# A change to a kernel

A Trainium2 kernel in raw Bass. Each change is traced through the code before it is run; then its result is given, and at the end why.

## The inputs

From the reference program:

~~~python
D_MODEL = 1024
BATCH = 1
SEQ = 1024
DEPTH = 1
CHUNK = 64
D_MIX = D_MODEL
RWKV_HEADS = 8
RWKV_HEAD_DIM = 64
RWKV_WIDTH = RWKV_HEADS * RWKV_HEAD_DIM
DECAY_RANK = 64
A_RANK = 64
GATE_RANK = 128
GN_EPS = 64e-5
ATTN_HEADS = 8
ATTN_HEAD_DIM = 64
ATTN_WIDTH = ATTN_HEADS * ATTN_HEAD_DIM
IDX_HEADS = 8
IDX_DIM = 64
MAX_TOPK = 256
Q_BLOCK = 64
REL_BUCKETS = 32
REL_MAX_DISTANCE = 128
D_FF = 4 * D_MODEL
PLE_DIM = 256
NORM_EPS = 1e-6
LN_EPS = 1e-6
NEG_INF = -1e30
RWKV_SPLITS = (RWKV_WIDTH, DECAY_RANK, RWKV_WIDTH, RWKV_WIDTH, A_RANK, GATE_RANK)
RWKV_COLS = sum(RWKV_SPLITS)
DSA_SPLITS = (ATTN_WIDTH, ATTN_WIDTH, ATTN_WIDTH, IDX_HEADS * IDX_DIM, IDX_DIM, IDX_HEADS)
DSA_COLS = sum(DSA_SPLITS)
IN_COLS = RWKV_COLS + DSA_COLS
kernel_name = 'hybrid_rwkv7_dsa_stream_block'
_drawn_inputs = setup_inputs
def setup_inputs(seed: int = 0) -> dict:
    key = jax.random.key(seed)
    ks = iter(jax.random.split(key, 32))
    nrm = lambda shape, s: jax.random.normal(next(ks), shape, jnp.float32) * s
    gain = lambda shape: 1.0 + nrm(shape, 0.05)
    H, N = RWKV_HEADS, RWKV_HEAD_DIM
    return {
        'x': nrm((BATCH, SEQ, D_MODEL), 1.0),
        'p': nrm((DEPTH, BATCH, SEQ, PLE_DIM), 1.0),
        'w_in': nrm((DEPTH, D_MODEL, IN_COLS), D_MODEL ** -0.5),
        'shift_mu': jax.random.uniform(next(ks), (DEPTH, RWKV_COLS), jnp.float32),
        'rwkv_w0': nrm((DEPTH, RWKV_WIDTH), 1.0) - 1.0,
        'rwkv_w2': nrm((DEPTH, DECAY_RANK, RWKV_WIDTH), 0.5 * DECAY_RANK ** -0.5),
        'rwkv_a0': nrm((DEPTH, RWKV_WIDTH), 0.1),
        'rwkv_a2': nrm((DEPTH, A_RANK, RWKV_WIDTH), 0.5 * A_RANK ** -0.5),
        'rwkv_g2': nrm((DEPTH, GATE_RANK, RWKV_WIDTH), GATE_RANK ** -0.5),
        'rwkv_k_k': 0.85 + nrm((DEPTH, RWKV_WIDTH), 0.05),
        'rwkv_k_a': 1.0 + nrm((DEPTH, RWKV_WIDTH), 0.05),
        'rwkv_r_k': nrm((DEPTH, H, N), 0.1),
        'rwkv_ln_g': gain((DEPTH, RWKV_WIDTH)),
        'rwkv_ln_b': nrm((DEPTH, RWKV_WIDTH), 0.02),
        'idx_k_ln_g': gain((DEPTH, IDX_DIM)),
        'idx_k_ln_b': nrm((DEPTH, IDX_DIM), 0.02),
        'rel_bias': nrm((REL_BUCKETS, ATTN_HEADS), 0.5),
        'w_out': nrm((DEPTH, D_MIX, D_MODEL), D_MIX ** -0.5),
        'w_ffn1': nrm((DEPTH, D_MODEL, D_FF), D_MODEL ** -0.5),
        'w_ffn2': nrm((DEPTH, D_FF, D_MODEL), D_FF ** -0.5),
        'w_ple': nrm((DEPTH, PLE_DIM, D_MODEL), PLE_DIM ** -0.5),
        'w_ple_gate': nrm((DEPTH, D_MODEL, D_MODEL), D_MODEL ** -0.5),
        'norm_mix_pre': gain((DEPTH, D_MODEL)),
        'norm_mix_post': gain((DEPTH, D_MODEL)),
        'norm_ffn_pre': gain((DEPTH, D_MODEL)),
        'norm_ffn_post': gain((DEPTH, D_MODEL)),
        'norm_ple_pre': gain((DEPTH, D_MODEL)),
        'norm_ple_post': gain((DEPTH, D_MODEL)),
    }
def setup_inputs(seed=0):
    import zlib
    import numpy as np
    out = dict(_drawn_inputs(seed))
    spreads = {}
    factors = {'rwkv_k_k': 19.687,
     'rwkv_ln_b': 4.167,
     'idx_k_ln_g': 2.935,
     'idx_k_ln_b': 19.26,
     'norm_ple_pre': 5.697}
    for name, (base, spread) in spreads.items():
        noise = np.random.default_rng([zlib.crc32(name.encode()), seed]).standard_normal(out[name].shape)
        drawn = base * np.exp(spread * noise) if base else spread * noise
        out[name] = __import__('jax').numpy.asarray(drawn.astype(out[name].dtype))
    for name, factor in factors.items():
        out[name] = (out[name] * factor).astype(out[name].dtype)
    return out
~~~

## The kernel

This version passes the check below. Parts that the changes do not touch are left out, as marked.

~~~python
from contextlib import ExitStack
import numpy as np
import concourse.bass as bass
from concourse import mybir
from concourse.alu_op_type import AluOpType as ALU
F32 = mybir.dt.float32
F32R = mybir.dt.float32r
U32 = mybir.dt.uint32
I32 = mybir.dt.int32
ACT = mybir.ActivationFunctionType
P = 128
SEQ = 1024
D = 1024
KB = D // P
HALF = 512
# ... lines 16 to 18 left out
TILES = SEQ // P
CHUNK = 64
HEADS = 8
PAIRS = HEADS // 2
N = 64
# ... lines 24 to 35 left out
LEVELS = (1, 2, 4, 8, 16, 32)
# ... lines 37 to 47 left out
class Scope(ExitStack):
# ... lines 49 to 57 left out
    def pb(self, name, shape, dtype):
        return self.enter_context(self.nc.psum_tensor(f"{name}_{self.tag}", shape, dtype))
# ... lines 60 to 90 left out
    row, col = t[:, None] % CHUNK, np.arange(CHUNK)[None, :]
# ... lines 92 to 113 left out
class Norm:
    QS = HALF // P
    def __init__(self, nc, ctx, name, src, gain, common, by_block=False, added=False):
# ... lines 117 to 132 left out
    def square(self, act, n):
# ... lines 134 to 142 left out
        act.activation(to, self.src[:, k, h * HALF:(h + 1) * HALF], ACT.Square).then_inc(self.squared, 1)
# ... lines 144 to 153 left out
        last = max(n for n in range(NH * KB) if self.step(n)[0] == h)
# ... lines 155 to 165 left out
    def take_root(self, act, h):
        act.wait_ge(self.summed, h + 1 if self.added is not None else (h + 1) * KB)
# ... lines 168 to 185 left out
def norms(nc, common, x, y=None, post=None, pre=None, hi=None, lo=None, load=None, w=None, tiles=None,
          summed_y=None):
    STEPS = NH * KB
    blocks = [(n, n % KB, slice(n // KB * HALF, (n // KB + 1) * HALF)) for n in range(STEPS)]
    with Scope(nc) as ctx:
# ... lines 191 to 193 left out
        loaded = [ctx.sem(f"x_loaded{k}") for k in range(KB)] if load is not None else None
# ... lines 195 to 219 left out
        def _(act):
# ... lines 221 to 229 left out
            if pre is not None:
# ... lines 231 to 240 left out
                for m, k, cut in blocks:
# ... lines 242 to 244 left out
                    act.activation(hi[:, k, cut], out_x[:, m % 4, :], ACT.Copy).then_inc(rounded, 1)
# ... lines 246 to 306 left out
class Weights:
# ... lines 308 to 318 left out
    def start_rounding(self, act):
        for u in range(2):
            act.wait_ge(self.loaded[u], 16)
            act.activation(self.hi[u][:, :], self.raw[:, u, :], ACT.Copy).then_inc(self.rounded, 1)
# ... lines 323 to 333 left out
    def round(self, act, j, i, u):
        act.wait_ge(self.loaded[u], i * 16 + 16)
        act.wait_ge(self.multiplied, j + 1)
        act.activation(self.hi[u][:, :], self.raw[:, u, :], ACT.Copy).then_inc(self.rounded, 1)
# ... lines 338 to 340 left out
def dense_block(pe, acc, w, u, hi, lo, k, kblocks, width, m):
    col = slice(k * width + m * P, k * width + (m + 1) * P)
    for h in range(NH):
        cut = slice(h * HALF, (h + 1) * HALF)
        pe.matmul(acc[:, cut], w.hi[u][:, col], hi[:, k, cut], start=(k == 0), stop=False)
        pe.matmul(acc[:, cut], w.hi[u][:, col], lo[:, k, cut], start=False, stop=False)
        last = pe.matmul(acc[:, cut], w.lo[u][:, col], hi[:, k, cut], start=False, stop=(k == kblocks - 1))
    return last
def dense(pe, acc, w, u, hi, lo, kblocks, width, m):
    for h in range(NH):
        cut = slice(h * HALF, (h + 1) * HALF)
# ... lines 352 to 357 left out
class Projection:
    def __init__(self, nc, ctx, io, zT, hi, lo, first, w, own_place=True):
# ... lines 360 to 362 left out
        self.acc = ctx.pb("z_acc", [P, 2, SEQ], F32)
# ... lines 364 to 369 left out
    def store(self, sp, j, u, more=True):
# ... lines 371 to 383 left out
    def copy(self, act, j, i, u):
        act.wait_ge(self.w.multiplied, j + 3)
        act.wait_ge(self.stored[u], i * 16 + 16)
        act.activation(self.z[:, u, :], self.acc[:, u, :], ACT.Copy).then_inc(self.copied, 1)
def ffn(nc, io, hi, lo, total, w):
# ... lines 389 to 391 left out
    with Scope(nc) as ctx:
# ... lines 393 to 396 left out
        acc = ctx.pb("ffn_acc", [P, 2, 2, SEQ], F32)
# ... lines 398 to 454 left out
def project_out(nc, io, sources, hi, lo, out, x, norm):
    with Scope(nc) as ctx:
# ... lines 457 to 459 left out
        acc = ctx.pb("out_acc", [P, 2, SEQ], F32)
# ... lines 461 to 464 left out
        def _(sp):
            for j in range(2):
                w.load(sp, io["w_out"][j], j, j)
            for k, src in enumerate(sources):
# ... lines 469 to 479 left out
        def _(act):
            for k in range(KB):
                act.wait_ge(loaded[k % RAW], 16 * (k // RAW + 1))
                act.activation(hi[:, k, :], raw[:, k % RAW, :], ACT.Copy).then_inc(rounded, 1)
# ... lines 484 to 527 left out
def per_layer(nc, io, hi, lo, out, w, norm):
    PB = PLE // P
    with Scope(nc) as ctx:
# ... lines 531 to 535 left out
        acc = ctx.pb("gate_acc", [P, SEQ], F32)
        acc_p = ctx.pb("p_acc", [P, SEQ], F32)
# ... lines 538 to 547 left out
        def _(act):
            act.wait_ge(rows_loaded, 32)
            for k in range(2 * PB):
                act.activation(rows_hi[:, k, :], raw[:, k, :], ACT.Copy).then_inc(rows_rounded, 1)
# ... lines 552 to 575 left out
        def _(pe):
            for j in range(KB):
# ... lines 578 to 587 left out
                for h in range(NH):
                    cut = slice(h * HALF, (h + 1) * HALF)
# ... lines 590 to 605 left out
A_T, R_T, B_T, K_T, V_T, BONUS, GATE = range(7)
def project_and_prepare(nc, io, zT, hi, lo, out, rw, dec, w):
    HEAD = PAIR_BLK + 3
    COUNT = KI_BLK + 1
    with Scope(nc) as ctx:
# ... lines 611 to 618 left out
        csum, before = ctx.sb("rate_sum", [P, SEQ], F32), ctx.sb("rate_sum_before", [P, SEQ], F32)
        e_c = ctx.sb("exp_c", [P, SEQ], F32)
        e_neg, e_before = rate, before
        kk, sq = ctx.sb("kk", [P, SEQ], F32), ctx.sb("kk_squared", [P, SEQ], F32)
# ... lines 623 to 629 left out
        ps_w, ps_a = [ctx.pb(n, [P, SEQ], F32) for n in ("ps_w_and_g", "ps_a_and_norm")]
# ... lines 631 to 645 left out
        def _(sp):
# ... lines 647 to 650 left out
            def load_parameters(p, e):
                for dst, src in ((pars, "pair"), (w2a2s, "w2a2"), (g2s, "g2")):
                    sp.dma_start(dst[e][:, :], io[src][p]).then_inc(ldp[e], 16)
            load_parameters(0, 0)
            for p, blocks, i, e in steps(sp):
                sp.wait_ge(done, p + 1)
                load_parameters(p + 1, 1 - e)
                for b, (j, _, u) in enumerate(blocks[:3]):
# ... lines 659 to 670 left out
        def _(act):
            def copy(j, b, u):
                act.wait_ge(w.multiplied, j + 3)
                act.activation(z[b][:, 1:SEQ + 1], proj.acc[:, u, :], ACT.Copy).then_inc(proj.copied, 1)
            proj.credit_copied(act)
            for j in range(HEAD):
# ... lines 677 to 681 left out
                if j == PAIR_BLK + 1:
                    act.wait_ge(mixed_wg, 2)
                    act.activation(wa[0:N, :], out[0:N, 0, :], ACT.Tanh).then_inc(acted_wg, 1)
                    act.activation(wa[N:P, :], out[N:P, 0, :], ACT.Copy).then_inc(acted_wg, 1)
                    act.activation(sg[:, :], out[:, 1, :], ACT.Sigmoid).then_inc(acted_wg, 1)
            for p, blocks, _, e in steps(act):
                par = pars[e]
                def copy_next(b):
                    act.wait_ge(zstored[b], p * 16 + 16)
                    copy(blocks[b][0], b, blocks[b][2])
                w.round(act, *blocks[1])
# ... lines 693 to 696 left out
                act.activation(sq[:, :], kk[:, :], ACT.Square).then_inc(squares, 1)
                w.round(act, *blocks[2])
# ... lines 699 to 706 left out
                act.activation(e_before[:, :], before[:, :], ACT.Exp, scale=-KAPPA).then_inc(exped, 1)
                act.wait_ge(low_rank, p * 3 + 3)
                act.wait_ge(stored, p * 112 + 112)
                act.activation(out[:, GATE, :], ps_g[:, :], ACT.Copy).then_inc(copied, 1)
                w.round(act, *blocks[3])
# ... lines 712 to 719 left out
            for j in range(COUNT - 2, COUNT):
                act.wait_ge(w.multiplied, j + 3)
                act.activation(last_places[j % 2][:, :], proj.acc[:, j % 2, :], ACT.Copy).then_inc(proj.copied, 1)
        @block.tensor
        def _(pe):
# ... lines 725 to 728 left out
            def both(ps, lhs, rhs):
                for h in range(NH):
                    cut = slice(h * HALF, (h + 1) * HALF)
                    last = pe.matmul(ps[:, cut], lhs, rhs[:, cut], start=True, stop=True)
                return last
            for p, blocks, i, e in steps(pe):
# ... lines 735 to 740 left out
                proj.multiply(pe, blocks[0][0], blocks[0][2])
# ... lines 742 to 745 left out
                for j, _, u in blocks[1:3]:
# ... lines 747 to 750 left out
        def _(pool):
# ... lines 752 to 755 left out
            for p, blocks, i, e in steps(pool):
                par = pars[e]
                w.remainder(pool, blocks[1][0], blocks[1][2])
                w.remainder(pool, blocks[2][0], blocks[2][2])
# ... lines 760 to 767 left out
                w.remainder(pool, blocks[3][0], blocks[3][2])
            w.remainder(pool, COUNT - 1, (COUNT - 1) % 2)
        @block.vector
        def _(dve):
# ... lines 772 to 789 left out
            for p, _, i, e in steps(dve):
# ... lines 791 to 798 left out
                dve.tensor_scalar(kk[:, :], k[:, :], par[:, K_K:K_K + 1], None, ALU.mult).then_inc(kk_ready, 1)
# ... lines 800 to 810 left out
                link(dve.tensor_scalar(root[:, :], root[:, :], 1e-12, None, ALU.max))
                link(dve.reciprocal(inv[:, :], root[:, :]))
                link(dve.tensor_tensor(kk[:, :], kk[:, :], inv[:, :], ALU.mult))
                link(dve.tensor_tensor(a[:, :], a[:, :], kk[:, :], ALU.mult))
                dve.wait_ge(exped, p * 3 + 3)
# ... lines 816 to 822 stand in the diff
            link.leave(2 * PER, PAIRS // 2)
def need(eng, sem, count):
    if count > 0:
        eng.wait_ge(sem, count)
def rwkv_chunks(nc, io, rw, dec, y):
    LV = len(LEVELS) - 1
    HH = HEADS // 2
    SLOTS = 5
    STEPS = range(-1, TILES + 2)
# ... lines 832 to 837 stand in the diff
        ident = tab[:, CI:CI + P]
        ones2 = tab[:, CB:CB + P]
        causal2 = tab[:, CM:CM + 2 * N].rearrange("p (o t) -> p o t", o=1).broadcast_to([P, HH, 2 * N])
        unit = tab[:, CE:CE + N].rearrange("p (o t) -> p o t", o=1).broadcast_to([P, 2 * HH, N])
        def region(l, x):
            at = tab[:, CP + l * 2 * N:CP + (l + 1) * 2 * N].rearrange("p (x o t) -> p x o t", x=2, o=1)
            return at[:, x, :, :].broadcast_to([P, x.stop - x.start, HH, N]).bitcast(U32)
# ... lines 845 to 851 left out
        tm = rotating("by_time", [P, 4, 2, 2, N])
        mx = rotating("masked_products", [P, HH, 4, N])
        tt = rotating("inverse_and_transpose", [P, 2, HH, N])
        gg = rotating("lower_ak_v", [P, HH, N])
        add = rotating("from_own_chunk", [P, HH, 2 * N])
        xs = per_half("level_product", [P, HH, N])
        wt = per_half("w_transposed", [P, 2, 2, N])
        ur = per_half("u_and_r_state", [P, HH, 2, N])
        state = per_half("state", [P, 2, N])
        kept = per_half("state_decayed", [P, 2, N])
        osb = per_half("o", [P, HH, N])
        st6 = per_half("bn_stats", [P, HH, 6])
        mv = per_half("mean_var", [P, HH, 2])
        std = per_half("std", [P, HH])
        rstd = per_half("rstd", [P, HH])
        on = per_half("o_normed", [P, 2, 2, N])
        ysum = per_half("y_before_gate", [P, 2, P])
        bonus = per_half("bonus_v", [P, 2, P])
        yo = [[ctx.sb(f"y_out{h}{u}", [P, 2, P], F32) for u in range(2)] for h in range(2)]
        ps_x = [ctx.pb(f"ps_level_x{h}", [P, HALF], F32) for h in range(2)]
        ps_t = [ctx.pb(f"ps_level_sum{h}", [P, 2, HH, N], F32) for h in range(2)]
        bank = [ctx.pb(f"ps_pieces{h}", [P, 2, HALF], F32) for h in range(2)]
        by_head = [b[:, :, :].rearrange("p e (q w) -> p (e q) w", q=2) for b in bank]
        def sems(name):
            return [ctx.sem(f"{name}{h}") for h in range(2)]
        (turned, by_time, products1, cut1, t0_ready, products2, cut2, unit_set, own_products, own_copied,
         tg_done, tg_copied, wt_done, wt_copied, level_x, level_x_copied, level_sum, level_added,
         ws_done, u_ready, kb_done, state_ready, state_decayed, o2_done, o_ready, stats, rooted, inverted, normed,
         y_turned, y_copied, y_summed, y_gated) = [sems(n) for n in (
            "turned", "by_time", "products1", "cut1", "t0_ready", "products2", "cut2", "unit_set", "own_products", "own_copied",
            "tg_done", "tg_copied", "wt_done", "wt_copied", "level_x", "level_x_copied", "level_sum", "level_added",
# ... lines 883 to 888 left out
        def slots():
            for s in STEPS:
                for n in range(2 * LV):
                    yield s, n, [(0, n, s)] + ([(1, n - 1, s)] if n else [(1, 2 * LV - 1, s - 1)])
        @block.sync
        def _(sp):
# ... lines 895 to 908 left out
                                 yo[h][i % 2][:, :, :]).then_inc(stored[h][i % 2], 16)
                    if i + SLOTS < TILES:
                        load(i + SLOTS, h)
            for h in range(2):
                for u in range(2):
# ... lines 914 to 943 stand in the diff
                    return
                pe.wait_ge(loaded[h][f % SLOTS], 32 * (f // SLOTS + 1))
                need(pe, own_copied[h], 2 * f)
                need(pe, state_ready[h], 4 * upto(s - 1))
                need(pe, o_ready[h], upto(s - 1))
                for x, which in enumerate((A_T, B_T, K_T, V_T)):
                    for q in range(2):
# ... lines 951 to 956 stand in the diff
                    return
# ... lines 958 to 968 stand in the diff
                if f >= TILES:
                    return
                pe.wait_ge(cut1[h], f + 1)
                pe.wait_ge(t0_ready[h], f + 1)
                F = fac[f % SLOTS]
# ... lines 974 to 980 stand in the diff
                if not 0 <= i < TILES:
                    return
                need(pe, cut2[h], upto(s + 2))
                need(pe, state_ready[h], 4 * upto(s - 1))
                need(pe, o_ready[h], upto(s - 1))
                pe.wait_ge(normed[h], 2 * i + 2)
                for q in range(2):
                    pe.transpose(bank[h][:, 0, q * P:(q + 1) * P], on[h][:, q, :, :], ident)
                pe.matmul(bank[h][:, 1, 0:2 * P], ones2, fac[i % SLOTS][:, 2 * h:2 * h + 2, BONUS, :], start=True, stop=True).then_inc(y_turned[h], 1)
            def own_chunk(h, s):
                f, t = s + 1, s - 1
                need(pe, y_copied[h], 3 * upto(s - 1))
# ... lines 993 to 1010 stand in the diff
                if not 0 <= t < TILES:
                    return
                pe.wait_ge(own_copied[h], 2 * upto(s + 2))
# ... lines 1014 to 1021 stand in the diff
                if not 0 <= t < TILES:
                    return
                pe.wait_ge(wt_copied[h], t + 1)
                if t == 0 and j == 0:
                    pe.wait_ge(zeroed, 1)
                need(pe, u_ready[h], 2 * t + j)
                need(pe, state_ready[h], 2 * (2 * t + j))
                for q in range(2):
                    for e, k in enumerate(half):
                        pe.matmul(bank[h][c, e, q * 4 * N:(q * 4 + 1) * N], wt[h][k, j, q, :], state[h][k, q, :], start=True, stop=True)
                    for e, k in enumerate(half):
                        last = pe.matmul(bank[h][c, e, (q * 4 + 1) * N:(q * 4 + 2) * N], fac[t % SLOTS][k, 2 * h + q, R_T, c], state[h][k, q, :], start=True, stop=True)
                last.then_inc(ws_done[h], 1)
            def into_state(h, s, j):
                t, c = s - 1, half[j]
# ... lines 1037 to 1039 left out
                for q in range(2):
                    for e, k in enumerate(half):
                        pe.matmul(bank[h][k, 0, q * N:(q + 1) * N], tm[h][t % 3][c, TK, q, e, :], tm[h][t % 3][c, TV, q, e, :], start=True, stop=False)
                    for e, k in enumerate(half):
                        last = pe.matmul(bank[h][k, 0, q * N:(q + 1) * N], tm[h][t % 3][c, TB, q, e, :], ur[h][c, 2 * e + q, 0, :], start=False, stop=True)
                last.then_inc(kb_done[h], 1)
                if j == 1:
                    for hd in range(HH):
                        for c in half:
                            last = pe.matmul(bank[h][c, 1, hd * N:(hd + 1) * N], mx[h][t % 3][c, hd, BR, :], ur[h][c, hd, 0, :], start=True, stop=True)
# ... lines 1050 to 1060 stand in the diff
                    elif k == 1:
                        multiply_b(h, at)
                    elif k == 2:
                        multiply_k(h, at)
                    elif k == 3:
                        turn_y(h, at)
                    elif k == 4:
                        own_chunk(h, at)
                    elif k == 5:
                        turn_w(h, at)
                    elif k in (6, 8):
                        from_state(h, at, k // 8)
                    else:
                        into_state(h, at, k // 9)
        @block.scalar
        def _(act):
            def copy_x(h, s, l):
                if not 0 <= s < TILES:
                    return
                act.wait_ge(level_x[h], LV * s + l + 1)
                act.activation(xs[h][:, :, :], ps_x[h][:, 0:HH * N], ACT.Copy).then_inc(level_x_copied[h], 1)
# ... lines 1082 to 1090 stand in the diff
                        if f < TILES:
                            act.wait_ge(turned[h], f + 1)
                            need(act, kb_done[h], 2 * (f - 2))
                            act.activation(tm[h][f % 3][:, :, :, :, :], bank[h][:, :, :], ACT.Copy).then_inc(by_time[h], 1)
                        if 0 <= i < TILES:
                            act.wait_ge(stats[h], 8 * i + 8)
                            act.activation(std[h][:, :], mv[h][:, :, 1], ACT.Sqrt, bias=gn_eps[:, 0:1]).then_inc(rooted[h], 1)
                        if f < TILES:
                            need(act, wt_done[h], f - 2)
                            act.activation(tt[h][f % 3][:, :, :, :], unit, ACT.Copy).then_inc(unit_set[h], 1)
                    elif k == 4:
                        if f < TILES:
                            act.wait_ge(own_products[h], f + 1)
                            need(act, tg_done[h], f - 2)
                            pair = bank[h][:, 0, :].rearrange("p (h w) -> p h w", h=HH)
                            act.activation(gg[h][f % 3][:, :, :], pair[:, :, 0:N], ACT.Copy).then_inc(own_copied[h], 1)
                            need(act, u_ready[h], 2 * (f - 2))
                            act.activation(add[h][f % 3][:, :, N:2 * N], pair[:, :, N:2 * N], ACT.Copy).then_inc(own_copied[h], 1)
                        if 0 <= t < TILES:
                            act.wait_ge(tg_done[h], t + 1)
                            act.activation(add[h][t % 3][:, :, 0:N], bank[h][:, 1, 0:HH * N].rearrange("p (h w) -> p h w", h=HH), ACT.Copy).then_inc(tg_copied[h], 1)
                    elif k == 5:
                        if 0 <= t < TILES:
                            act.wait_ge(wt_done[h], t + 1)
                            act.activation(wt[h][:, :, :, :], bank[h][:, :, 0:2 * N], ACT.Copy).then_inc(wt_copied[h], 1)
        @block.gpsimd
        def _(pool):
            for h in range(2):
                last = pool.memset(state[h][:, :, :], 0.0)
# ... lines 1120 to 1122 left out
            for s, n, pieces in slots():
                for h, k, at in pieces:
# ... lines 1125 to 1127 left out
                    if k == 1 and 0 <= i < TILES:
                        pool.wait_ge(inverted[h], i + 1)
                        need(pool, y_turned[h], i)
# ... lines 1131 to 1133 left out
                    elif k == 4 and 0 <= i < TILES:
# ... lines 1135 to 1137 left out
                        need(pool, stored[h][i % 2], 16 * (i // 2))
                        pool.tensor_tensor(yo[h][i % 2][:, :, :], ysum[h][:, :, :], fac[i % SLOTS][:, 2 * h:2 * h + 2, GATE, :], ALU.mult).then_inc(y_gated[h], 1)
                    elif k in (6, 8) and 0 <= t < TILES:
                        n = 2 * t + k // 8
                        need(pool, state_ready[h], 2 * n)
                        pool.tensor_tensor(kept[h][:, :, :], state[h][:, :, :], dec[:, 2 * h:2 * h + 2, n:n + 1].broadcast_to([P, 2, N]), ALU.mult).then_inc(state_decayed[h], 1)
        @block.vector
        def _(dve):
            def add_level(h, s, l):
                if not 0 <= s < TILES:
                    return
                x = slice(0, 2) if l < LV - 1 else slice(1, 2)
                dve.wait_ge(level_sum[h], LV * s + l + 1)
                dve.copy_predicated(tt[h][s % 3][:, x, :, :], region(l + 1, x), ps_t[h][:, x, :, :]).then_inc(level_added[h], 1)
# ... lines 1152 to 1159 stand in the diff
                        if f < TILES:
                            dve.wait_ge(products1[h], f + 1)
                            need(dve, o2_done[h], f - 2)
# ... lines 1163 to 1169 stand in the diff
                    elif k == 2:
                        if f < TILES:
                            dve.wait_ge(products2[h], f + 1)
                            dve.tensor_tensor(mx[h][f % 3][:, :, KA:KR + 1, :].rearrange("p h x t -> p h (x t)"), by_head[h][:, :, 0:2 * N], causal2, ALU.mult).then_inc(cut2[h], 1)
                    elif k == 3:
                        if 0 <= i < TILES:
                            dve.wait_ge(y_turned[h], i + 1)
                            need(dve, y_gated[h], i)
                            for q in range(2):
                                p = 2 * h + q
                                dve.tensor_scalar(ysum[h][:, q, :], bank[h][:, 0, q * P:(q + 1) * P], ln[:, p, 0:1], ln[:, p, 1:2], ALU.mult, ALU.add).then_inc(y_copied[h], 1)
                            dve.tensor_tensor(bonus[h][:, :, :], bank[h][:, 1, 0:2 * P].rearrange("p (q t) -> p q t", q=2), fac[i % SLOTS][:, 2 * h:2 * h + 2, V_T, :], ALU.mult).then_inc(y_copied[h], 1)
                    elif k in (6, 8):
                        if 0 <= t < TILES:
                            j, c = k // 8, half[k // 8]
                            dve.wait_ge(ws_done[h], 2 * t + j + 1)
                            dve.wait_ge(tg_copied[h], t + 1)
                            dve.wait_ge(own_copied[h], 2 * t + 2)
                            need(dve, o2_done[h], t)
                            dve.tensor_tensor(ur[h][c, :, :, :].rearrange("p h x v -> p h (x v)"), by_head[h][c, :, 0:2 * N], add[h][t % 3][c, :, :], ALU.add).then_inc(u_ready[h], 1)
                    elif k in (7, 9):
                        if 0 <= t < TILES:
# ... lines 1192 to 1194 left out
                            for q in range(2):
                                p = 2 * h + q
                                dve.scalar_tensor_tensor(state[h][:, q, :], bank[h][:, 0, q * N:(q + 1) * N], dec[:, p, n:n + 1], kept[h][:, q, :], ALU.mult, ALU.add).then_inc(state_ready[h], 1)
                            if k == 9:
                                dve.wait_ge(o2_done[h], t + 1)
                                need(dve, normed[h], 2 * t)
                                dve.tensor_tensor(osb[h][:, :, :], bank[h][:, 1, 0:HH * N].rearrange("p (h v) -> p h v", h=HH), ur[h][:, :, 1, :], ALU.add).then_inc(o_ready[h], 1)
                                dve.wait_ge(o_ready[h], t + 1)
                                for hd in range(HH):
                                    dve.bn_stats(st6[h][:, hd, :], osb[h][:, hd, :]).then_inc(stats[h], 1)
                                dve.wait_ge(stats[h], 8 * t + 4)
                                for hd in range(HH):
                                    dve.bn_aggr(mv[h][:, hd, :], st6[h][:, hd, :]).then_inc(stats[h], 1)
def index_prepare(nc, io, zT, kiT, wi):
    with Scope(nc) as ctx:
# ... lines 1210 to 1217 left out
        ps_k = ctx.pb("ps_key", [P, TILES, P], F32)
# ... lines 1219 to 1262 left out
def index_scores(nc, io, zT, kiT, wi, score, causal):
    tiles = list(range(FIRST, TILES))
    with Scope(nc) as ctx:
        qi = ctx.sb("index_queries", [P, 2, PAIRS, P], F32)
        rl = ctx.sb("index_relu", [P, 2, SEQ], F32)
        ps = ctx.pb("ps_index", [P, 2, SEQ], F32)
# ... lines 1269 to 1272 left out
        def _(sp):
            sp.dma_start(causal[:, :], io["causal"]).then_inc(cl, 16)
            for j, t in enumerate(tiles):
# ... lines 1276 to 1279 left out
        def _(pe):
            for j, t in enumerate(tiles):
                keys = (t + 1) * P
                pe.wait_ge(loaded[j % 2], 16 * (j // 2 + 1))
                for h in range(HEADS):
# ... lines 1285 to 1287 left out
                    for c in range(0, keys, HALF):
                        cut = slice(c, min(c + HALF, keys))
# ... lines 1290 to 1292 left out
        def _(act):
            for j, t in enumerate(tiles):
# ... lines 1295 to 1302 left out
        def _(dve):
            link = Link(dve, own)
            for j, t in enumerate(tiles):
# ... lines 1306 to 1318 left out
def project_and_select(nc, io, zT, hi, lo, score, mask, causal, va, near):
    tiles = list(range(FIRST, TILES))
    T = len(tiles)
    COUNT = ZBLKS - AV_BLK
    with Scope(nc) as ctx:
# ... lines 1324 to 1327 left out
        count, kept, need = [ctx.sb(n, [P, T], F32) for n in ("count", "count_of_best", "need")]
        from_kept, of_ties = [ctx.sb(n, [P, T], F32) for n in ("need_from_count", "need_of_ties")]
        above, equal = [[ctx.sb(f"{n}{v}", [P, SEQ], F32) for v in range(2)] for n in ("above", "equal")]
        rank, one = proj.z[:, 0, :], ctx.sb("one", [P, 1], F32)
# ... lines 1332 to 1337 left out
        ps_b = ctx.pb("ps_bias", [P, 2, HALF], F32)
        ps_v = ctx.pb("ps_values", [P, SEQ], F32)
# ... lines 1340 to 1345 left out
        both = slice(shared[0] - FIRST, shared[1] - FIRST + 1)
# ... lines 1347 to 1375 left out
        def _(act):
# ... lines 1377 to 1389 left out
            for h in range(HEADS):
                act.wait_ge(biased, h + 1)
                act.activation(vec[:, h, :], ps_b[:, h % 2, 0:BVEC], ACT.Copy).then_inc(bias_copied, 1)
            for p in range(PAIRS):
                act.wait_ge(v_done, p + 1)
                act.activation(va[:, :, p, :], ps_v[:, :].rearrange("s (t f) -> s t f", t=TILES), ACT.Copy).then_inc(v_copied, 1)
            for j, t in enumerate(tiles):
                act.wait_ge(summed, j + 1)
                act.activation(mask[t][:, :], above[j % 2][:, 0:(t + 1) * P], ACT.Copy, scale=-NEG, bias=NEG).then_inc(mask_out, 1)
# ... lines 1399 to 1428 left out
        def _(dve):
# ... lines 1430 to 1436 left out
            for j, t in enumerate(tiles):
                link(dve.memset(limit[:, j:j + 1], float(2 * TOPK - (t + 1) * P if t in shared else TOPK)))
            def find_bit(n):
# ... lines 1440 to 1446 left out
                for j, t in enumerate(tiles):
# ... lines 1448 to 1452 left out
                dve.copy_predicated(kept[:, :], reached[:, :].bitcast(U32), count[:, :])
                link(dve.copy_predicated(best[:, :], reached[:, :].bitcast(U32), thr[:, :]))
# ... lines 1455 to 1477 left out
            for j, t in enumerate(tiles):
# ... lines 1479 to 1482 left out
                link(dve.scalar_tensor_tensor(need[:, j:j + 1], rank[:, keys - 1:keys], of_ties[:, j:j + 1], from_kept[:, j:j + 1], ALU.mult, ALU.add))
                link(dve.scalar_tensor_tensor(eq[:, c], rank[:, c], need[:, j:j + 1], eq[:, c], ALU.is_le, ALU.mult))
# ... lines 1485 to 1488 left out
def attend(nc, io, zT, y, mask, va, near):
# ... lines 1490 to 1492 left out
    with Scope(nc) as ctx:
# ... lines 1494 to 1505 left out
        ps_s = [ctx.pb(f"ps_logits{e}", [P, SEQ], F32) for e in range(2)]
        ps_p = ctx.pb("ps_probs_transposed", [P, SEQ], F32)
        ps_o = [ctx.pb(f"ps_o_and_transposed{v}", [P, HALF], F32) for v in range(2)]
# ... lines 1509 to 1543 left out
        def _(pe):
# ... lines 1545 to 1547 left out
            def logits(k):
# ... lines 1549 to 1553 left out
                for c in range(0, keys, HALF):
                    cut = slice(c, min(c + HALF, keys))
# ... lines 1556 to 1577 left out
            for k, (ahead, now, before, past) in steps():
                if past is not None:
                    turn_o(past)
                if ahead is not None:
                    logits(ahead)
                if now is not None:
                    turn(now, 0)
                if before is not None:
                    weigh(before, 1)
                if now is not None:
# ... lines 1588 to 1590 left out
        def _(act):
            def scale(p):
                act.wait_ge(loaded[p % 2], 32 * (p // 2 + 1))
                act.activation(qs[p % 2][:, :], qT[p % 2][:, :], ACT.Copy, scale=N ** -0.5).then_inc(scaled, 1)
            def copy(k, e):
# ... lines 1596 to 1599 left out
                act.activation(ptr[e][:, 0:(t + 1) * P], ps_p[:, 0:(t + 1) * P], ACT.Copy).then_inc(turned_copied, 1)
# ... lines 1601 to 1608 left out
            for k, (ahead, now, before, past) in steps():
                if k % TILES == 0 and k // TILES + 1 < PAIRS:
                    scale(k // TILES + 1)
                for e in range(2):
                    if now is not None:
                        copy(now, e)
                for e in range(2):
                    if ahead is not None:
# ... lines 1617 to 1748 left out
def lay_out(inputs):
# ... lines 1750 to 1766 left out
    pair = np.stack(mu_of + [pick("rwkv_" + n) for n in ("w0", "a0", "k_k", "k_a", "r_k")], 2)
# ... lines 1768 to 1805 left out
~~~

## The check

Each version is built for the chip and then run in the instruction-level simulator with its race detector on. The run must end, and the outputs must be finite and agree with the reference within bounds. A version can fail by a data race, a semaphore race, a deadlock, NaN or inf, wrong values, a read of memory that it has not written, or a refusal by the build. The simulator fills memory that was never written with NaN and refuses most reads of bytes that still belong to an earlier tile. The race detector takes semaphore waits and drains, with what follows from them, as order. Queue order serves between TensorE's matmuls and transposes, except in the row-tile case below; on another engine it does not order a compute instruction's write after an earlier compute instruction's read, whatever the distance. It also counts as data races, when nothing orders them, two engines on one PSUM bank and 32-partition quadrant, reads included; two matmuls from different row tiles of one tiling mode into one bank and quadrant; and two Pool instructions in which different Q7 cores both read or both write the same 16 partitions, the cores being counted from each operand's start partition. A wait on an engine's compute instruction covers its earlier compute instructions. Most reads of SBUF or PSUM bytes last written under another tensor's name are refused, padding included.

## Change 1, to the kernel above

~~~diff
--- before.py
+++ after.py
@@ -816,7 +816,9 @@
                 dve.wait_ge(stored, p * 112 + 112)
                 dve.sem_inc(wait_passed, 1)
                 dve.scalar_tensor_tensor(out[:, BONUS, :], r[:, :], par[:, R_K:R_K + 1], k[:, :], ALU.mult, ALU.mult)
-                dve.scalar_tensor_tensor(out[:, A_T, :], kk[:, :], -1.0, e_before[:, :], ALU.mult, ALU.mult)
+                for c in range(2):
+                    by_chunk = lambda x: x.rearrange("p (i c t) -> p i c t", i=TILES, c=2)
+                    dve.scalar_tensor_tensor(by_chunk(out[:, A_T, :])[:, :, 1 - c, :], by_chunk(kk[:, :])[:, :, c, :], -1.0, by_chunk(e_before[:, :])[:, :, c, :], ALU.mult, ALU.mult)
                 dve.tensor_tensor(out[:, R_T, :], r[:, :], e_c[:, :], ALU.mult)
                 dve.tensor_tensor(out[:, B_T, :], a[:, :], e_neg[:, :], ALU.mult)
                 dve.tensor_tensor(out[:, K_T, :], k[:, :], e_neg[:, :], ALU.mult).then_inc(done, 1)
@@ -832,6 +834,7 @@
     BA, BR, KA, KR = range(4)
     TA, TB, TK, TV = range(4)
     half = [slice(c * N, (c + 1) * N) for c in range(2)]
+    over = ((half[0], half[1]), (half[1], half[0]))
     upto = lambda n: min(max(n, 0), TILES)
     with Scope(nc) as ctx:
         tab = ctx.sb("shape_table", [P, CW], F32)
@@ -914,30 +917,30 @@
                     sp.wait_ge(stored[h][u], 16 * (TILES // 2))
         @block.tensor
         def _(pe):
-            def take_x(h, s, l):
-                if not 0 <= s < TILES:
-                    return
-                if l == 0:
-                    pe.wait_ge(cut1[h], s + 1)
-                    pe.wait_ge(t0_ready[h], s + 1)
-                else:
-                    pe.wait_ge(level_added[h], LV * s + l)
+            def levels(hx, hs, sx, ss, lx, ls):
+                x, m = 0 <= sx < TILES, 0 <= ss < TILES
+                if x and lx == 0:
+                    pe.wait_ge(cut1[hx], sx + 1)
+                    pe.wait_ge(t0_ready[hx], sx + 1)
+                elif x:
+                    pe.wait_ge(level_added[hx], LV * sx + lx)
+                if m:
+                    pe.wait_ge(level_x_copied[hs], LV * ss + ls + 1)
+                    need(pe, level_added[hs], LV * ss + ls)
                 for hd in range(HH):
-                    for c in half:
-                        last = pe.matmul(ps_x[h][c, hd * N:(hd + 1) * N], mx[h][s % 3][c, hd, BA, :], tt[h][s % 3][c, 0, hd, :], start=True, stop=True)
-                last.then_inc(level_x[h], 1)
-            def take_sum(h, s, l):
-                if not 0 <= s < TILES:
-                    return
-                pe.wait_ge(level_x_copied[h], LV * s + l + 1)
-                need(pe, level_added[h], LV * s + l)
-                for hd in range(HH):
-                    if l < LV - 1:
-                        for c in half:
-                            pe.matmul(ps_t[h][c, 0, hd, :], tt[h][s % 3][c, 1, hd, :], xs[h][c, hd, :], start=True, stop=True)
-                    for c in half:
-                        last = pe.matmul(ps_t[h][c, 1, hd, :], xs[h][c, hd, :], tt[h][s % 3][c, 1, hd, :], start=True, stop=True)
-                last.then_inc(level_sum[h], 1)
+                    if x:
+                        for a, b in over:
+                            last_x = pe.matmul(ps_x[hx][b, hd * N:(hd + 1) * N], mx[hx][sx % 3][a, hd, BA, :], tt[hx][sx % 3][a, 0, hd, :], start=True, stop=True)
+                    if m:
+                        for a, b in over:
+                            last_s = pe.matmul(ps_t[hs][b, 1, hd, :], xs[hs][b, hd, :], tt[hs][ss % 3][b, 1, hd, :], start=True, stop=True)
+                        if ls < LV - 1:
+                            for a, b in over:
+                                last_s = pe.matmul(ps_t[hs][a, 0, hd, :], tt[hs][ss % 3][b, 1, hd, :], xs[hs][b, hd, :], start=True, stop=True)
+                if x:
+                    last_x.then_inc(level_x[hx], 1)
+                if m:
+                    last_s.then_inc(level_sum[hs], 1)
             def turn(h, s):
                 f = s + 1
                 if f >= TILES:
@@ -951,6 +954,9 @@
                         at = (x % 2 * 2 + q) * P
                         last = pe.transpose(bank[h][:, x // 2, at:at + P], fac[f % SLOTS][:, 2 * h + q, which, :], ident)
                 last.then_inc(turned[h], 1)
+            def a_and_r(F, c):
+                blocks = F.rearrange("f x (c t) -> f (x c) t", c=2)
+                return blocks[:, 2 * A_T + 1:2 * R_T + 1, :] if c is half[0] else blocks[:, 2 * A_T:2 * R_T + 2:3, :]
             def multiply_b(h, s):
                 f = s + 1
                 if f >= TILES:
@@ -958,11 +964,12 @@
                 pe.wait_ge(by_time[h], f + 1)
                 F = fac[f % SLOTS]
                 for q in range(2):
-                    for c in half:
+                    for c, o in over:
                         for e, k in enumerate(half):
-                            pe.matmul(bank[h][c, e, q * 4 * N:(q * 4 + 1) * N], F[k, 2 * h + q, A_T, c], F[k, 2 * h + q, B_T, c], start=True, stop=True)
+                            pe.matmul(bank[h][c, e, q * 4 * N:(q * 4 + 1) * N], F[k, 2 * h + q, A_T, o], F[k, 2 * h + q, B_T, c], start=True, stop=True)
+                            pe.matmul(bank[h][o, e, (q * 4 + 3) * N:(q * 4 + 4) * N], F[k, 2 * h + q, B_T, c], F[k, 2 * h + q, A_T, o], start=True, stop=True)
                         for e, k in enumerate(half):
-                            last = pe.matmul(bank[h][c, e, (q * 4 + 1) * N:(q * 4 + 3) * N], F[k, 2 * h + q, B_T, c], F[k, 2 * h + q, A_T:R_T + 1, c], start=True, stop=True)
+                            last = pe.matmul(bank[h][c, e, (q * 4 + 1) * N:(q * 4 + 3) * N], F[k, 2 * h + q, B_T, c], a_and_r(F[k, 2 * h + q], c), start=True, stop=True)
                 last.then_inc(products1[h], 1)
             def multiply_k(h, s):
                 f = s + 1
@@ -974,7 +981,7 @@
                 for q in range(2):
                     for c in half:
                         for e, k in enumerate(half):
-                            last = pe.matmul(bank[h][c, e, q * 4 * N:(q * 4 + 2) * N], F[k, 2 * h + q, K_T, c], F[k, 2 * h + q, A_T:R_T + 1, c], start=True, stop=True)
+                            last = pe.matmul(bank[h][c, e, q * 4 * N:(q * 4 + 2) * N], F[k, 2 * h + q, K_T, c], a_and_r(F[k, 2 * h + q], c), start=True, stop=True)
                 last.then_inc(products2[h], 1)
             def turn_y(h, s):
                 i = s - 2
@@ -993,18 +1000,19 @@
                 need(pe, cut2[h], upto(s + 2))
                 if f < TILES:
                     pe.wait_ge(by_time[h], f + 1)
-                    for x, which in enumerate((KA, KR)):
-                        for hd in range(HH):
-                            for c in half:
-                                last = pe.matmul(bank[h][c, 0, (2 * hd + x) * N:(2 * hd + x + 1) * N], mx[h][f % 3][c, hd, which, :],
-                                                 tm[h][f % 3][c, TV, hd % 2, hd // 2, :], start=True, stop=True)
+                    for hd in range(HH):
+                        v = tm[h][f % 3][:, TV, hd % 2, hd // 2, :]
+                        for a, b in over:
+                            pe.matmul(bank[h][b, 0, 2 * hd * N:(2 * hd + 1) * N], mx[h][f % 3][a, hd, KA, :], v[a], start=True, stop=True)
+                        for c in half:
+                            last = pe.matmul(bank[h][c, 0, (2 * hd + 1) * N:(2 * hd + 2) * N], mx[h][f % 3][c, hd, KR, :], v[c], start=True, stop=True)
                     last.then_inc(own_products[h], 1)
                 if 0 <= t < TILES:
                     pe.wait_ge(level_added[h], LV * t + LV)
                     pe.wait_ge(own_copied[h], 2 * t + 2)
                     for hd in range(HH):
-                        for c in half:
-                            last = pe.matmul(bank[h][c, 1, hd * N:(hd + 1) * N], tt[h][t % 3][c, 1, hd, :], gg[h][t % 3][c, hd, :], start=True, stop=True)
+                        for a, b in over:
+                            last = pe.matmul(bank[h][a, 1, hd * N:(hd + 1) * N], tt[h][t % 3][b, 1, hd, :], gg[h][t % 3][b, hd, :], start=True, stop=True)
                     last.then_inc(tg_done[h], 1)
             def turn_w(h, s):
                 t = s - 1
@@ -1014,8 +1022,8 @@
                 pe.wait_ge(tg_copied[h], t + 1)
                 for q in range(2):
                     for e, k in enumerate(half):
-                        for j, c in enumerate(half):
-                            last = pe.matmul(bank[h][k, j, q * N:(q + 1) * N], tm[h][t % 3][c, TA, q, e, :], tt[h][t % 3][c, 1, 2 * e + q, :], start=True, stop=True)
+                        for j, (a, b) in enumerate(over):
+                            last = pe.matmul(bank[h][k, j, q * N:(q + 1) * N], tm[h][t % 3][b, TA, q, e, :], tt[h][t % 3][b, 1, 2 * e + q, :], start=True, stop=True)
                 last.then_inc(wt_done[h], 1)
             def from_state(h, s, j):
                 t, c = s - 1, half[j]
@@ -1050,11 +1058,10 @@
                     last.then_inc(o2_done[h], 1)
             pe.wait_ge(tab_ld, 32)
             for s, n, pieces in slots():
-                for h in range(2):
-                    if n % 2 == 0:
-                        take_x(h, s, n // 2)
-                    else:
-                        take_sum(h, s, n // 2)
+                if n % 2 == 0:
+                    levels(0, 1, s, s if n else s - 1, n // 2, n // 2 - 1 if n else LV - 1)
+                else:
+                    levels(1, 0, s, s, n // 2, n // 2)
                 for h, k, at in pieces:
                     if k == 0:
                         turn(h, at)
@@ -1082,9 +1089,7 @@
             act.wait_ge(tab_ld, 32)
             act.wait_ge(eps_set, 1)
             for s, n, pieces in slots():
-                if n % 2 == 0:
-                    for h in range(2):
-                        copy_x(h, s, n // 2)
+                copy_x(n % 2, s, n // 2)
                 for h, k, at in pieces:
                     f, t, i = at + 1, at - 1, at - 2
                     if k == 0:
@@ -1152,8 +1157,11 @@
             dve.wait_ge(tab_ld, 32)
             for s, n, pieces in slots():
                 if n % 2:
-                    for h in range(2):
-                        add_level(h, s, n // 2)
+                    add_level(0, s, n // 2)
+                elif n:
+                    add_level(1, s, n // 2 - 1)
+                else:
+                    add_level(1, s - 1, LV - 1)
                 for h, k, at in pieces:
                     f, t, i = at + 1, at - 1, at - 2
                     if k == 1:
@@ -1163,7 +1171,7 @@
                             dve.tensor_tensor(mx[h][f % 3][:, :, BA:BR + 1, :].rearrange("p h x t -> p h (x t)"), by_head[h][:, :, N:3 * N], causal2, ALU.mult).then_inc(cut1[h], 1)
                             dve.wait_ge(unit_set[h], f + 1)
                             dve.copy_predicated(tt[h][f % 3][:, :, :, :], region(0, slice(0, 2)),
-                                                by_head[h][:, :, 0:2 * N].rearrange("p h (x t) -> p x h t", x=2)).then_inc(t0_ready[h], 1)
+                                                by_head[h].rearrange("p h (x t) -> p x h t", x=4)[:, 0:4:3, :, :]).then_inc(t0_ready[h], 1)
                         if 0 <= i < TILES:
                             dve.wait_ge(rooted[h], i + 1)
                             dve.reciprocal(rstd[h][:, :], std[h][:, :]).then_inc(inverted[h], 1)
~~~

### Trace

1. Hunks in order.
- H1: `out[:, A_T, :]` is written by two DVE ops; chunk c of each 128-token tile goes to position 1-c.
- H2: `over`, the pairs (half0, half1) and (half1, half0).
- H3: `levels` replaces `take_x` and `take_sum`; touches `ps_x`, `ps_t`, `mx` BA, `tt`, `xs`, `cut1`, `t0_ready`, `level_added`, `level_x_copied`, `level_x`, `level_sum`.
- H4: `a_and_r`, a view of the A and R blocks.
- H5: `multiply_b` reads A at `o` and adds a matmul into `bank[h][o, e]`, column block q*4+3.
- H6: `multiply_k` uses `a_and_r`.
- H7: `own_chunk` writes KA on partitions b and TG on partitions a.
- H8: `turn_w` reads partitions b.
- H9 to H11: the PE, ACT and DVE slot schedules stagger half 1 by one slot.
- H12: `copy_predicated` into `tt` reads blocks 0 and 3.

2. H1. Each view is [128, 8, 64] fp32 in SBUF from partition 0, legal on VectorE. The two writes are disjoint, and `kk` and `e_before` are only read. The later `.then_inc(done, 1)` on DVE covers both. A of chunk c now lies at columns o.

3. H4. `fac` holds x blocks of 128 tokens, so block index is 2x+c, with A_T=0, R_T=1.
- half0: `[1:3]` gives A position 1 (chunk 0) and R chunk 0.
- half1: `[0:4:3]` gives A position 0 (chunk 1) and block 3, R chunk 1.
Both are [64, 2, 64], as before. The allocation of `fac` is left out. `c is half[0]` holds in both callers, since `over` stores the same slice objects.

4. H5 banks. `bank[h]` is [128, 2, 512] fp32, one 2 KiB bank per e. The row tile is k = half[e] and the bank is e, so each bank sees a single row tile. For q=1 the new block is columns 448:512, inside the bank. Block 3 on `o` holds B_c^T A_c, the same as block 1 on c. Each matmul is a lone start/stop group. The Trainium skill, "PSUM — Partial Sum Buffer", states that a first matmul clears written-bits and not data, so neighbouring blocks survive. Over both c, block 3 is written on all 128 partitions before `products1`.

5. Layout of `tt` (H12). x=0 takes block 0, on c: A_c^T B_c for chunk c. x=1 takes block 3, which on partitions b belongs to chunk a. So `tt[:,0]` is straight and `tt[:,1]` is swapped. The contents of the tables behind `unit`, `region` and `causal2` are made in lines left out; the printed line `row, col = t[:, None] % CHUNK` suggests rows repeat per 64. The DVE read follows `products1[h] >= f+1`; the block is overwritten by `multiply_b` of the next tile after `by_time`, whose `turn` follows `cut2`-gated work, and `multiply_k` waits on `t0_ready`.

6. Layout in `levels`.
- X: `mx[a, BA]` and `tt[a, 0]` are chunk a; the output on b makes `xs` swapped.
- `ps_t[b,1]`: `xs[b]` and `tt[b,1]` are both chunk a; output on b, swapped like `tt[:,1]`.
- `ps_t[a,0]`: `tt[b,1]` and `xs[b]`, chunk a, output on a, straight like `tt[:,0]`.
At l=4 `add_level` reads only x=1, which is written. The operand order equals the old code.

7. Row tiles in `levels`. Do two row tiles meet on one bank and quadrant?
- `ps_x`: partitions b always come from row tile a, a fixed mapping.
- `ps_t[h]` is [128, 2, 4, 64] fp32 = 2048 bytes per partition, one bank for both x.
With hd=0, ls<4, the four sum matmuls are:
 1. row half1 into partitions 64:128, x=1;
 2. row half0 into partitions 0:64, x=1;
 3. row half1 into partitions 0:64, x=0;
 4. row half0 into partitions 64:128, x=0.
Matmuls 2 and 3 are adjacent, both 64x64 tiles, from different row tiles, into quadrants 0 and 1 of the same bank. Matmuls 1 and 4 do likewise on quadrants 2 and 3. No `wait_ge` or drain stands between them. The old code used row c for output c throughout, so it never mixed row tiles.

8. Is queue order enough there? The check denies queue order across row tiles and counts exactly this pair as a data race. The same skill page says different row tiles cannot access one bank at once, that software must synchronise them, and that disjoint columns still collide. Matmul start and end order on TensorE does not prevent overlap. The first case is s=0, n=1: `levels(1, 0, 0, 0, 0, 0)`, m true, ls=0<4. The race exists on every schedule.

9. Is that point reached? LV=5. At s=-1 no level runs; pieces for h=0 at -1 prepare f=0, and h=1 runs one slot later.
- s=0, n=0: X(0, l=0) waits `cut1[0]>=1`, `t0_ready[0]>=1`, raised at s=-1, k=1; ss=-1, no sum. ACT `copy_x(0,0,0)` waits `level_x[0]>=1`.
- n=1: X(1,0) waits `cut1[1]>=1`, raised at s=-1, n=2. Sum(0,0) waits `level_x_copied[0]>=1`, met by n=0.
- n=2: X(0,1) waits `level_added[0]>=1` from DVE at n=1; sum(1,0) waits `level_x_copied[1]>=1`.
- n=9: X(1,4), sum(0,4). The next n=0 runs sum(1,4) with ss=s-1, and DVE adds it in the same slot.
- Last: sum(1,4) of tile 7 falls at s=8, within STEPS up to 9.
Counts stay at 5 per tile. `own_chunk(1, s)` at n=5 needs `level_added[1] >= 5t+5`, t=s-1, raised at n=0. No cycle appears.

10. Removed waits. Every wait of `take_x` and `take_sum` reappears in `levels`. The rewrite of `ps_x` follows the earlier wait on `level_x_copied`; the rewrite of `xs` follows `level_x`, a later TensorE instruction than the sum that read it.

11. H7. KA goes from row a to partitions b of `bank[h][:,0]`; KR goes from row c to partitions c of that bank. For hd=0, row half1 writes partitions 0:64 (KA) and row half0 then writes partitions 0:64 (KR) with no wait. This is the same fault, reached at s=-1, n=4, f=0, earlier than step 8. For values, `gg` is swapped and TG reads `tt[b,1]`, `gg[b]`, output on a, straight for `add`; bank 1 keeps a fixed mapping.

12. H8. The transposed swapped A puts chunk a on partitions b of `tm` TA. For j=0, b=half1 is chunk 0, into bank 0; j=1 uses half0, bank 1. One row tile per bank, values consistent.

13. Weighing. The layouts agree and the semaphore counts match, so neither wrong values nor a hang follows from the printed lines. Two unordered pairs of matmuls from different row tiles share a bank and quadrant: first KA/KR in `own_chunk` at s=-1, n=4, then the two sums into `ps_t[0]` at s=0, n=1. Both are certain on every schedule, and the run is expected to stop on a data race.

Verdict before the run: it fails with a data race (chance of passing: 6 in 100).

### Result

The version failed with a data race.

~~~text
PsumBankConflict: PSUM bank conflict (core 0): PE WRITE(ps_pieces0_13) and the earlier PE WRITE(ps_pieces0_13) both use PSUM bank 4, partitions 0-31, and nothing orders them: the earlier instruction is PE instruction #2452 and engine PE is only synchronized with PE instructions through #2442. PSUM collision: two Tensor Engine matmuls from different row tiles (stationary operands at SBUF partitions 64 and 0, tiling mode 64x64) write the same PSUM bank quadrant (partitions 0-63 and 0-63) without ordering. The PE array runs different row tiles of one tiling mode concurrently; on trn2 this is NRT error 1004 (PSUM_COLLISION) at 4 or more fp32 columns per matmul and silently wrong sums at 1-2 columns.
Prior Instruction I-6011 :  PE Matmult out=[dt.float32@ps_pieces0_13_set:[[1024, 64], [1, 64]]] in=[dt.float32@by_time00_13_set+66304:[[1024, 64], [1, 64]], dt.float32@masked_products00_13_set+65664:[[1024, 64], [1, 64]]] start_tensor_calc=True stop_tensor_calc=True tile_size=(64, 64) tile_position=(64, 0) 
Current Instruction I-6012 :  PE Matmult out=[dt.float32@ps_pieces0_13_set+64:[[1024, 64], [1, 64]]] in=[dt.float32@by_time00_13_set+768:[[1024, 64], [1, 64]], dt.float32@masked_products00_13_set+192:[[1024, 64], [1, 64]]] start_tensor_calc=True stop_tensor_calc=True tile_size=(64, 64) tile_position=(0, 0) 
~~~

## Trying a fix

Step 11 found this: I-6011 is the KA product from row tile 64, I-6012 the KR product from row tile 0, both on partitions 0-63 of ps_pieces0, bank 4. A completion wait must part the groups; step 7's ps_t sums need the same.

~~~diff
--- before.py
+++ after.py
@@ -876,4 +876,6 @@
         bank = [ctx.pb(f"ps_pieces{h}", [P, 2, HALF], F32) for h in range(2)]
         by_head = [b[:, :, :].rearrange("p e (q w) -> p (e q) w", q=2) for b in bank]
+        swapped_done = [ctx.sem(f"swapped_done{h}") for h in range(2)]
+        straight_done = [ctx.sem(f"straight_done{h}") for h in range(2)]
         def sems(name):
             return [ctx.sem(f"{name}{h}") for h in range(2)]
@@ -935,9 +937,12 @@
                         for a, b in over:
                             last_s = pe.matmul(ps_t[hs][b, 1, hd, :], xs[hs][b, hd, :], tt[hs][ss % 3][b, 1, hd, :], start=True, stop=True)
-                        if ls < LV - 1:
-                            for a, b in over:
-                                last_s = pe.matmul(ps_t[hs][a, 0, hd, :], tt[hs][ss % 3][b, 1, hd, :], xs[hs][b, hd, :], start=True, stop=True)
                 if x:
                     last_x.then_inc(level_x[hx], 1)
+                if m and ls < LV - 1:
+                    last_s.then_inc(straight_done[hs], 1)
+                    pe.wait_ge(straight_done[hs], (LV - 1) * ss + ls + 1)
+                    for hd in range(HH):
+                        for a, b in over:
+                            last_s = pe.matmul(ps_t[hs][a, 0, hd, :], tt[hs][ss % 3][b, 1, hd, :], xs[hs][b, hd, :], start=True, stop=True)
                 if m:
                     last_s.then_inc(level_sum[hs], 1)
@@ -1004,5 +1009,9 @@
                         v = tm[h][f % 3][:, TV, hd % 2, hd // 2, :]
                         for a, b in over:
-                            pe.matmul(bank[h][b, 0, 2 * hd * N:(2 * hd + 1) * N], mx[h][f % 3][a, hd, KA, :], v[a], start=True, stop=True)
+                            last = pe.matmul(bank[h][b, 0, 2 * hd * N:(2 * hd + 1) * N], mx[h][f % 3][a, hd, KA, :], v[a], start=True, stop=True)
+                    last.then_inc(swapped_done[h], 1)
+                    pe.wait_ge(swapped_done[h], f + 1)
+                    for hd in range(HH):
+                        v = tm[h][f % 3][:, TV, hd % 2, hd // 2, :]
                         for c in half:
                             last = pe.matmul(bank[h][c, 0, (2 * hd + 1) * N:(2 * hd + 2) * N], mx[h][f % 3][c, hd, KR, :], v[c], start=True, stop=True)
~~~

Inside each group a quadrant sees one row tile, and the TensorE waits on its own completions order the groups. swapped_done reaches f + 1 and straight_done four per tile, so neither wait can starve. Later rewrites of ps_t follow level_added, and those of the pieces banks follow the copies out. The risks are four more semaphores against a total partly in left-out lines, and a layout slip that the race hid. Chance of passing: 86 in 100.

The patched version passed the check.

The run confirms that the waits on `swapped_done` and `straight_done` remove the data race and keep values and counts right; the patched version was not run on a chip. This is a cure: each wait orders two groups that share a bank. It gives up overlap between KA and KR, and between the `x=0` sums and the X and `x=1` matmuls issued before them. The `ps_t` hunk was not tested alone.

## Why change 1 failed

Two matmuls from different row tiles of one tiling mode that write one PSUM bank and quadrant need synchronisation; queue order does not supply it. The message and the Trainium skill, "PSUM — Partial Sum Buffer", agree on this. Before the change both matmuls went from c to c, so each quadrant saw one row tile.

By that skill page such a pair on a chip raises a collision error: 64 columns per matmul is above the four from which error 1004 was measured.

The trace in hindsight. The forecast was right. Step 11 decided it, and step 13 ranked its pair first.

Step 5 is false in "the block is overwritten by `multiply_b` of the next tile". In bank 0, block 3 for q=0, columns 192:256, is overwritten earlier, by `turn_y` (columns 0:256) or by `own_chunk`. Both wait on `cut2`, raised by a DVE instruction later than the read, so the access stays ordered.

Step 3 rested on the left-out allocation of `fac`, step 5 on left-out tables; the patched version's simulator pass supports both layouts. The `ps_t` race of steps 7 and 8 was never reached in the failing run, and the patch closed it before it could show.

To carry over. When a change alters the row tile of a matmul smaller than the array, or the bank or partitions it writes, list for each PSUM bank which row tile writes each quadrant between two waits. Outputs from different row tiles of one tiling mode need separate banks or quadrants, or a wait or an explicit drain between them.
